# A change to a kernel

A Trainium2 kernel in Tile for eight cores. Each change is traced through the code before it is run; then its result is given, and at the end why.

## The inputs

From the reference program:

~~~python
D_MODEL = 1024
BATCH = 1
SEQ = 512
DEPTH = 1
N_HEADS_A = 8
HEAD_DIM = 64
Q_RANK = 256
KV_RANK = 128
N_IDX_HEADS = 8
IDX_DIM = 64
TOPK_MAX = 256
Q_BLOCK = 128
REL_BUCKETS = 32
REL_MAX_DIST = 128
CONV_CH = 256
CONV_WIDTH = 3
N_MEM = 256
N_MEM_HEADS = 4
MIX_A = N_HEADS_A * HEAD_DIM
MIX_C = N_MEM_HEADS * HEAD_DIM
MIX_WIDTH = MIX_A + CONV_CH + MIX_C
IN_SIZES = (Q_RANK, KV_RANK, IDX_DIM, N_IDX_HEADS, CONV_CH, CONV_CH, CONV_CH, MIX_C)
IN_COLS = Q_RANK + KV_RANK + IDX_DIM + N_IDX_HEADS + 3 * CONV_CH + MIX_C
N_EXPERTS = 64
N_GROUPS = 8
TOPK_GROUPS = 4
TOP_K = 8
D_EXPERT = 256
ROUTED_SCALE = 2.5
MOE_BLOCK = 256
ALPHA = (2.0 * DEPTH) ** 0.25
BETA = (8.0 * DEPTH) ** -0.25
LN_EPS = 1e-5
RMS_EPS = 1e-6
kernel_name = 'hybrid_dsa_shortconv_memxattn_moe_deepnorm'
_drawn_inputs = setup_float32
def setup_float32(seed: int = 0) -> dict:
    key = jax.random.key(0)
    ks = iter(jax.random.split(key, 32))
    L = DEPTH
    def nrm(shape, fan_in, scale=1.0):
        return jax.random.normal(next(ks), shape, jnp.float32) * (scale * fan_in ** -0.5)
    def gain(shape):
        return 1.0 + 0.05 * jax.random.normal(next(ks), shape, jnp.float32)
    def small(shape, s):
        return s * jax.random.normal(next(ks), shape, jnp.float32)
    return {
        'x': jax.random.normal(next(ks), (BATCH, SEQ, D_MODEL), jnp.float32),
        'mem': jax.random.normal(next(ks), (BATCH, N_MEM, D_MODEL), jnp.float32),
        'w_in': nrm((L, D_MODEL, IN_COLS), D_MODEL),
        'q_norm_g': gain((L, Q_RANK)),
        'kv_norm_g': gain((L, KV_RANK)),
        'w_uq': nrm((L, Q_RANK, N_HEADS_A, HEAD_DIM), Q_RANK),
        'w_uk': nrm((L, KV_RANK, N_HEADS_A, HEAD_DIM), KV_RANK),
        'w_uv': nrm((L, KV_RANK, N_HEADS_A, HEAD_DIM), KV_RANK, BETA),
        'w_qidx': nrm((L, Q_RANK, N_IDX_HEADS, IDX_DIM), Q_RANK),
        'rel_bias': small((REL_BUCKETS, N_HEADS_A), 0.5),
        'conv_w': nrm((L, CONV_WIDTH, CONV_CH), CONV_WIDTH),
        'w_mem_k': nrm((L, D_MODEL, MIX_C), D_MODEL),
        'w_mem_v': nrm((L, D_MODEL, MIX_C), D_MODEL, BETA),
        'w_out': nrm((L, MIX_WIDTH, D_MODEL), MIX_WIDTH, BETA),
        'ln1_g': gain((L, D_MODEL)),
        'ln1_b': small((L, D_MODEL), 0.02),
        'w_router': nrm((L, D_MODEL, N_EXPERTS), D_MODEL),
        'router_bias': small((L, N_EXPERTS), 0.01),
        'w_e_gate': nrm((L, N_EXPERTS, D_MODEL, D_EXPERT), D_MODEL),
        'w_e_up': nrm((L, N_EXPERTS, D_MODEL, D_EXPERT), D_MODEL),
        'w_e_down': nrm((L, N_EXPERTS, D_EXPERT, D_MODEL), D_EXPERT, BETA),
        'w_s_gate': nrm((L, D_MODEL, D_EXPERT), D_MODEL),
        'w_s_up': nrm((L, D_MODEL, D_EXPERT), D_MODEL),
        'w_s_down': nrm((L, D_EXPERT, D_MODEL), D_EXPERT, BETA),
        'ln2_g': gain((L, D_MODEL)),
        'ln2_b': small((L, D_MODEL), 0.02),
    }
def setup_float32(seed=0):
    import zlib
    import numpy as np
    out = dict(_drawn_inputs(seed))
    spreads = {}
    factors = {'kv_norm_g': 3.637, 'ln2_b': 2.812}
    for name, (base, spread) in spreads.items():
        noise = np.random.default_rng([zlib.crc32(name.encode()), seed]).standard_normal(out[name].shape)
        drawn = base * np.exp(spread * noise) if base else spread * noise
        out[name] = jnp.asarray(drawn.astype(out[name].dtype))
    for name, factor in factors.items():
        out[name] = (out[name] * factor).astype(out[name].dtype)
    return out
def setup_inputs():
    return {k: jnp.asarray(v).astype(jnp.bfloat16) for k, v in setup_float32(0).items()}
~~~

## The kernel

This version passes the check below. Parts that the changes do not touch are left out, as marked.

~~~python
import math
import numpy as np
import ml_dtypes
import concourse.bass as bass
from concourse import mybir
from concourse.kernels.custom_comms.mesh import tile_mesh_einops_device
BF = mybir.dt.bfloat16
F32 = mybir.dt.float32
FR = mybir.dt.float32r
U32 = mybir.dt.uint32
ACT = mybir.ActivationFunctionType
OP = mybir.AluOpType
AX = mybir.AxisListType
GROUPS = [list(range(8))]
ALPHA = 2.0 ** 0.25
NEG = -1.0e30
CAP = 96
def input_shard_spec():
    A = ("core_a", "core_b", "hbm")
    return {
        "x": (None, A, None),
        "w_e_gate": (None, A, None, None),
        "w_e_up": (None, A, None, None),
        "w_e_down": (None, A, None, None),
    }
def _bf(a):
    return np.ascontiguousarray(np.asarray(a, np.float32)).astype(ml_dtypes.bfloat16)
def _bucket_onehot():
    n = np.arange(512)
    nf = np.maximum(n.astype(np.float32), np.float32(1.0))
    large = 16 + (np.log(nf / np.float32(16)) / np.float32(math.log(8.0)) * np.float32(16)).astype(np.int32)
    large = np.minimum(large, 31)
    b = np.where(n < 16, n, large)
    oh = np.zeros((32, 512), np.float32)
    for i in range(512):
        oh[b[511 - i], i] = 1.0
    return oh
def kernel(tc, ins, outs):
    nc = tc.nc
    out = outs[0]
    I = ins
    eye = np.eye(128, dtype=np.float32)
    def const(name, arr):
        return nc.inline_tensor(arr, name=name)
    fl = np.zeros((128, 128), np.float32)
# ... lines 46 to 57 left out
    cm = np.tile(tiny[None], (64, 1))
# ... lines 59 to 70 left out
    c_iotas = const("c_iotas", _bf(np.tile(np.arange(CAP)[None], (64, 1))))
# ... lines 72 to 76 left out
    c_late = const("c_late", _bf(np.concatenate([triu_, info.reshape(128, 128), np.tile(np.arange(CAP)[None], (128, 1)), selm.reshape(128, 256)], 1)))
    NLATE = 128 + 128 + CAP + 256
    tbias = nc.dram_tensor("tbias_scratch", [8, 1024], BF)
    xall = nc.dram_tensor("xall_scratch", [512, 1024], BF)
    part = nc.dram_tensor("part_scratch", [640, 1024], BF)
# ... lines 82 to 84 left out
    with es:
        wp = es.enter_context(tc.sbuf_pool(name="wp", bufs=1))
        cp = es.enter_context(tc.sbuf_pool(name="cp", bufs=1))
        pb = es.enter_context(tc.psum_pool(name="pb", bufs=1))
        def ps(tag, shape, dt=F32, bufs=1):
            return pb.tile(shape, dt, name=tag, tag=tag, bufs=bufs)
        def after(dma, ins):
            tc.add_manual_dep(dma.ins, ins.ins.name, mybir.DependencyInfo(mybir.DependencyClass.Sync, mybir.DependencyReason.DATA), reason="prefetch behind the exchange")
        x_sb = cp.tile([64, 1024], BF, name="x_sb")
        nc.sync.dma_start(out=x_sb[:], in_=I["x"][0])
        id2 = cp.tile([128, 256], BF, name="id2")
# ... lines 96 to 98 left out
        winf = wp.tile([128, 12288], BF, name="winf", tag="A")
# ... lines 100 to 105 left out
        early = cp.tile([128, 320], BF, name="early")
        nc.sync.dma_start(out=early[:], in_=c_early[:, :])
        ident, flip, i2 = early[:, 0:128], early[:, 128:256], early[:, 256:320]
        gkv = cp.tile([128, 1], BF, name="gkv")
        nc.scalar.dma_start(out=gkv[:], in_=I["kv_norm_g"][0].rearrange("(p k) -> p k", k=1))
        gq = cp.tile([128, 2], BF, name="gq")
        nc.scalar.dma_start(out=gq[:], in_=I["q_norm_g"][0].rearrange("(k p) -> p k", p=128))
        relb = cp.tile([32, 8], BF, name="relb")
        nc.gpsimd.dma_start(out=relb[:], in_=I["rel_bias"][:, :])
        oh = ap_.tile([32, 512], BF, name="oh")
        nc.gpsimd.dma_start(out=oh[:], in_=c_oh[:, :])
        wqidx = ap_.tile([128, 2, 512], BF, name="wqidx")
        nc.sync.dma_start(out=wqidx[:], in_=I["w_qidx"][0].rearrange("(k p) h d -> p k (h d)", p=128))
        cmk = ap_.tile([64, 512], BF, name="cmk")
        nc.sync.dma_start(out=cmk[:], in_=c_cmask[:, bass.ds(448 - pid * 64, 512)])
        wuq = ap_.tile([128, 2, 512], BF, name="wuq")
        nc.sync.dma_start(out=wuq[:], in_=I["w_uq"][0].rearrange("(k p) h d -> p k (h d)", p=128))
        wuk = ap_.tile([128, 512], BF, name="wuk")
        nc.sync.dma_start(out=wuk[:], in_=I["w_uk"][0].rearrange("c h d -> c (h d)"))
        eps6 = cp.tile([128, 1], F32, name="eps6")
        nc.vector.memset(eps6[:], 1e-6)
        ones32 = cp.tile([128, 128], F32, name="ones32")
        nc.vector.memset(ones32[:], 1.0)
        tbl = cp.tile([128, 1], F32, name="tbl")
        nc.scalar.activation(tbl[:], eps6[:], ACT.Sqrt)
        mhalf = cp.tile([128, 1], F32, name="mhalf")
        nc.vector.memset(mhalf[:], -0.5)
        mone = cp.tile([128, 2], F32, name="mone")
        nc.vector.memset(mone[:], -1.0)
        zw = cp.tile([128, 512], BF, name="zw")
        nc.vector.memset(zw[:], 0.0)
        def warm(n, tag, dep=None, lhs=None, rhs=None):
            pw_ = ps(tag, [128, 512])
            for _ in range(n):
                m = nc.tensor.matmul(pw_[:], zw[:, 0:128] if lhs is None else lhs, zw[:] if rhs is None else rhs, start=True, stop=True)
                if dep is not None:
                    after(m, dep)
        warm(6, "b3")
        xT = cp.tile([128, 8, 128], BF, name="xT")
# ... lines 145 to 153 left out
        gqf = cp.tile([128, 2], F32, name="gqf")
        nc.vector.tensor_copy(gqf[:], gq[:])
        gkvf = cp.tile([128, 1], F32, name="gkvf")
        nc.vector.tensor_copy(gkvf[:], gkv[:])
        def proj(dst, c0, c1):
            for k in range(8):
                m = nc.tensor.matmul(dst, win[:, k, c0:c1], xT[:, k, 0:64], start=(k == 0), stop=(k == 7))
            return m
        p_kv = ps("s0", [128, 64])
        proj(p_kv[:], 256, 384)
        sq = ap_.tile([128, 3, 64], F32, name="sq")
# ... lines 165 to 174 left out
        payf = cp.tile([128, 128], F32, name="pay")
        pay = payf[:].bitcast(BF)
        rst = ap_.tile([128, 2, 64], F32, name="rst")
        nc.scalar.activation(rst[:, 1, :], p_ss[:], ACT.Sqrt, bias=eps6[:], scale=1.0 / 128)
        nc.vector.reciprocal(rst[:, 1, :], rst[:, 1, :])
        gate = nc.vector.scalar_tensor_tensor(payf[:, 0:64], p_kv[:], gkvf[:], rst[:, 1, :], op0=OP.mult, op1=OP.mult)
# ... lines 181 to 183 left out
        all1f = ap_.tile([128, 8, 128], F32, name="all1")
# ... lines 185 to 190 left out
        cqh = ap_.tile([128, 2, 64], BF, name="cqh")
        cql = ap_.tile([128, 2, 64], BF, name="cql")
# ... lines 193 to 197 left out
        q1 = ap_.tile([128, 4, 2, 64], BF, name="q1")
# ... lines 199 to 217 left out
        rcol = ap_.tile([128, 1], F32, name="rcol")
        nc.scalar.activation(rst[:, 0, :], p_s2[:], ACT.Sqrt, bias=eps6[:], scale=1.0 / 256)
        nc.scalar.activation(rcol[:], p_s3[:], ACT.Sqrt, bias=eps6[:], scale=1.0 / 256)
        wcol = ap_.tile([128, 4], F32, name="wcol")
# ... lines 222 to 224 left out
        wsel = ap_.tile([128, 2, 4, 64], BF, name="wsel")
# ... lines 226 to 228 left out
        ckb = ap_.tile([128, 512], BF, name="ckb")
        nc.gpsimd.tensor_copy(ckb[:].rearrange("p (a b) -> p a b", a=8), all1f[:, :, 0:64])
        ckl = ap_.tile([128, 512], BF, name="ckl")
        nc.gpsimd.tensor_tensor(ckl[:].rearrange("p (a b) -> p a b", a=8), all1f[:, :, 0:64], ckb[:].rearrange("p (a b) -> p a b", a=8), op=OP.subtract)
        rh = ap_.tile([128, 4, 512], BF, name="rh", tag="rh")
        rl = ap_.tile([128, 4, 512], BF, name="rl", tag="rl")
# ... lines 235 to 249 left out
        for j in range(4):
            for w, src in ((0, rh), (1, rh), (0, rl)):
                for h in range(2):
                    nc.tensor.matmul(p_sc[h][64 * h:64 * h + 64, :], wsel[:, w, j, :], src[:, j, 256 * h:256 * h + 256], start=False, stop=(j == 3 and src is rl))
        score = ap_.tile([128, 256], F32, name="score")
        nc.scalar.activation(score[0:64, :], p_sc[0][0:64, :], ACT.Copy, scale=rcol[0:64, :])
        score_done = nc.vector.tensor_scalar(score[64:128, :], p_sc[1][64:128, :], rcol[64:128, :], None, op0=OP.mult)
        tb = ap_.tile([8, 1024], BF, name="tb", tag="tb")
        nc.gpsimd.memset(tb[:, 512:1024], NEG)
        p_tb = ps("s3", [8, 512])
        with tc.issue_after(score_done.ins):
            nc.tensor.matmul(p_tb[:], relb[:], oh[:], start=True, stop=True)
        nc.scalar.copy(tb[:, 0:512], p_tb[:])
        pid_v = nc.gpsimd.partition_id()
        flight = []
        def bulk(out, in_, dep=None, limit=1600000):
            d = nc.sync.dma_start(out=out, in_=in_)
            after(d, dep or gate)
            n = 2 * math.prod(out.shape)
            left = limit - n
            for e, m in reversed(flight):
                left -= m
                if left < 0:
                    after(d, e)
                    break
            flight.append((d, n))
        cw = ap_.tile([128, 2, 3], BF, name="cw")
        for k in range(2):
            bulk(cw[:, k, :], I["conv_w"][0].rearrange("j (k p) -> p k j", p=128)[:, k, :])
        cwf = ap_.tile([128, 2, 3], F32, name="cwf")
        nc.gpsimd.tensor_copy(cwf[:], cw[:])
        bigb = wp.tile([128, 8192], BF, name="bigb", tag="B")
        memt = bigb[:, 0:2048].rearrange("p (a d) -> p a d", a=2)
        bulk(memt, I["mem"][0].rearrange("(a p) d -> p a d", p=128))
        wmk = bigb[:, 2048:4096].rearrange("p (k c) -> p k c", k=8)
        bulk(wmk, I["w_mem_k"][0].rearrange("(p k) c -> p k c", k=8))
        for h in range(4):
            bulk(win[:, 2 * h:2 * h + 2, 512:1480], win_d[:, 2 * h:2 * h + 2, 512:1480])
        wmv = bigb[:, 4096:6144].rearrange("p (k c) -> p k c", k=8)
        bulk(wmv, I["w_mem_v"][0].rearrange("(p k) c -> p k c", k=8))
        bulk(tbias[:, :], tb[:])
        mT = bigb[:, 6144:8192].rearrange("p (k c) -> p k c", k=8)
        xr = ap_.tile([128, 512], BF, name="xr")
        for h in range(2):
            bulk(xr[64 * h:64 * h + 64, :], I["x"][0][:, 512 * h:512 * h + 512])
        swap_ = cp.tile([128, 256], F32, name="swap")
        bulk(swap_[:], c_swap[:, :])
        swap, pair = swap_[:, 0:128], swap_[:, 128:256]
        bsk = ap_.tile([128, 4, 512], BF, name="bsk")
        for h in range(2):
            v = tbias[h:h + 1, bass.ds(448 - pid * 64, 512)]
            bulk(bsk[64 * h:64 * h + 64, :, :], bass.AP(v.tensor, v.offset, [[1, 64], [2048, 4], [1, 512]]))
        wuv = ap_.tile([128, 512], BF, name="wuv")
        bulk(wuv[:], I["w_uv"][0].rearrange("c h d -> c (h d)"))
        wout = ap_.tile([128, 8, 1024], BF, name="wout")
        wout_d = I["w_out"][0].rearrange("(k p) c -> p k c", p=128)
        for h in (2, 3, 0, 1):
            bulk(wout[:, 2 * h:2 * h + 2, :], wout_d[:, 2 * h:2 * h + 2, :])
        gbn = cp.tile([128, 2, 512], BF, name="gbn")
        for n, v in enumerate((I["ln1_g"][0], I["ln1_b"][0])):
            for h in range(2):
                bulk(gbn[64 * h:64 * h + 64, n, :], v[512 * h:512 * h + 512].partition_broadcast(64))
        wr = cp.tile([128, 8, 64], BF, name="wr")
        bulk(wr[:], I["w_router"][0].rearrange("(k p) c -> p k c", p=128))
        gb1 = cp.tile([128, 2, 8], BF, name="gb1")
        bulk(gb1[:, 0, :], I["ln1_g"][0].rearrange("(k p) -> p k", p=128))
        bulk(gb1[:, 1, :], I["ln1_b"][0].rearrange("(k p) -> p k", p=128))
        rb = cp.tile([64, 64], BF, name="rb")
        bulk(rb[:], I["router_bias"][0].partition_broadcast(64))
        late = cp.tile([128, NLATE], BF, name="late")
        bulk(late[:], c_late[:, :])
        triu = late[:, 0:128]
        info_t = late[:, 128:256].rearrange("p (a b c) -> p a b c", a=4, b=8)
        iotas = late[:, 256:256 + CAP]
        selt = late[:, 256 + CAP:NLATE].rearrange("p (a b) -> p a b", a=4)
        slotc = cp.tile([128, 2], F32, name="slotc")
        bulk(slotc[:], c_slot[:, :])
        zt = ap_.tile([128, 256], BF, name="zt")
        nc.gpsimd.memset(zt[:], 0.0)
        wg, wu, wd = [None] * 8, [None] * 8, [None] * 8
        def load_expert(e, w, dep=None, limit=1600000):
            wg[e] = w[:, 0:2048].rearrange("p (k h) -> p k h", k=8)
            wu[e] = w[:, 2048:4096].rearrange("p (k h) -> p k h", k=8)
            wd[e] = w[:, 4096:6144].rearrange("p (c d) -> p c d", c=2)
            bulk(wg[e], I["w_e_gate"][0, e].rearrange("(p k) h -> p k h", k=8), dep, limit)
            bulk(wu[e], I["w_e_up"][0, e].rearrange("(p k) h -> p k h", k=8), dep, limit)
            bulk(wd[e], I["w_e_down"][0, e].rearrange("(c p) d -> p c d", p=128), dep, limit)
        for a in range(4):
            bulk(part[128 * a:128 * a + 128, :].rearrange("p (c f) -> p c f", c=4), zt[:].unsqueeze(1).to_broadcast([128, 4, 256]))
        wsh = wp.tile([128, 6144], BF, name="wsh")
        wsg = wsh[:, 0:2048].rearrange("p (k h) -> p k h", k=8)
        wsu = wsh[:, 2048:4096].rearrange("p (k h) -> p k h", k=8)
        wsd = wsh[:, 4096:6144].rearrange("p (c d) -> p c d", c=2)
        wes = [wp.tile([128, 6144], BF, name="we%d" % e) for e in range(4)]
        load_expert(0, wes[0][:])
        bulk(wsg.rearrange("p (a k) h -> p a k h", a=2), I["w_s_gate"][0].rearrange("(a p k) h -> p a k h", a=2, k=4))
        bulk(wsu.rearrange("p (a k) h -> p a k h", a=2), I["w_s_up"][0].rearrange("(a p k) h -> p a k h", a=2, k=4))
        bulk(wsd, I["w_s_down"][0].rearrange("(c p) d -> p c d", p=128))
        load_expert(1, wes[1][:])
        tc.no_sync_barrier()
        left = ap_.tile([128, 256], F32, name="left")
        mine = ap_.tile([128, 128], F32, name="mine")
        rounds = []
        for it in range(16):
            m8 = mine[:, 8 * it:8 * it + 8]
            src = score if it == 0 else left
            rounds.append(nc.vector.max(out=m8, in_=src[:]))
            if it < 15:
                nc.vector.match_replace(out=left[:], in_to_replace=m8, in_values=src[:], imm_value=-3.0e38)
        p_q = ps("s1", [128, 4, 64])
        for j in range(4):
            for n, (k, t) in enumerate([(0, cqh), (1, cqh), (0, cql), (1, cql)]):
                nc.tensor.matmul(p_q[:, j, :], wuq[:, k, 128 * j:128 * j + 128], t[:, k, :], start=(n == 0), stop=(n == 3))
        qf = ap_.tile([128, 4, 64], F32, name="qf", tag="qt", bufs=1)
        nc.scalar.activation(qf[:], p_q[:], ACT.Copy, scale=0.125)
        qh = ap_.tile([128, 4, 64], BF, name="qh")
        nc.gpsimd.tensor_copy(qh[:], qf[:])
        ql = ap_.tile([128, 4, 64], BF, name="ql")
# ... lines 368 to 371 left out
        wukT = ap_.tile([128, 4, 128], BF, name="wukT")
        nc.scalar.copy(wukT[:], p_ut[:])
        qlat = ap_.tile([128, 4, 2, 64], FR, name="qlat")
        for h2 in range(2):
            p_ql = ps("s%d" % (1 + 2 * h2), [128, 4, 64])
            r = slice(64 * h2, 64 * h2 + 64)
            for j in range(4):
                nc.tensor.matmul(p_ql[:, j, :], wukT[r, j, :], qh[r, j, :], start=True, stop=False)
                nc.tensor.matmul(p_ql[:, j, :], wukT[r, j, :], ql[r, j, :], start=False, stop=True)
            qt = ap_.tile([128, 4, 64], F32, name="qt", tag="qt", bufs=1)
            nc.scalar.copy(qt[:], p_ql[:])
            nc.gpsimd.tensor_tensor(qlat[:, :, h2, :], qt[:], rst[:, 0, :].unsqueeze(1).to_broadcast([128, 4, 64]), op=OP.mult)
        warm(2, "b3")
        y = ap_.tile([128, 8, 2, 64], BF, name="y")
        for g in range(2):
# ... lines 387 to 390 left out
            nc.scalar.copy(mT[:, 4 * g:4 * g + 4, :], p[:])
        warm(3, "b3")
        p_r = ps("s3", [128, 8, 64])
        for c in range(8):
            pr_done = proj(p_r[:, c, :], 456 + 128 * c, 456 + 128 * c + 128)
        rest = ap_.tile([128, 8, 64], F32, name="rest")
        rest_done = nc.scalar.copy(rest[:], p_r[:])
        u = ap_.tile([128, 2, 66], F32, name="u")
        nc.gpsimd.tensor_tensor(u[:, :, 2:66], rest[:, 2:4, :], rest[:, 4:6, :], op=OP.mult)
        uh = ap_.tile([128, 4], F32, name="uh")
        nc.gpsimd.tensor_copy(uh[:].rearrange("p (a b) -> p a b", a=2), u[:, :, 64:66])
        halo = ap_.tile([128, 9, 4], F32, name="halo")
        nc.vector.memset(halo[:, 0, :], 0.0)
        tile_mesh_einops_device(tc, halo[:, 1:9, :], uh[:], repeat="R p f -> S p R f", replica_groups=GROUPS)
        qm = ap_.tile([128, 2, 64], BF, name="qm")
        qm_done = nc.scalar.activation(qm[:], rest[:, 6:8, :], ACT.Copy, scale=0.125)
        with tc.issue_after(qm_done.ins):
            nc.scalar.activation(tbl[:], score[:, 0:1], ACT.Exp, scale=0.0)
        ckr = ap_.tile([128, 512], FR, name="ckr")
        nc.scalar.copy(ckr[:].rearrange("p (a b) -> p a b", a=8), all1f[:, :, 0:64])
        with tc.issue_after(pr_done.ins):
            kT = ap_.tile([128, 2, 256], BF, name="kT")
# ... lines 413 to 417 left out
            vm = ap_.tile([128, 2, 256], BF, name="vm")
# ... lines 419 to 423 left out
        pm = ap_.tile([128, 2, 256], BF, name="pm")
        mx = ap_.tile([128, 2], F32, name="mx")
        sm = ap_.tile([128, 2], F32, name="sm")
# ... lines 427 to 432 left out
        yb = ap_.tile([128, 2, 2, 64], F32, name="yb")
# ... lines 434 to 441 left out
        xa = ap_.tile([128, 512], F32, name="xa", tag="xa")
        with tc.issue_after(conv_done.ins):
            nc.gpsimd.tensor_scalar(xa[:], xr[:], ALPHA, None, op0=OP.mult)
        p_out = ps("s2", [128, 512])
        def out_proj(cs):
            for c in cs:
                for n in range(2):
                    for h in range(2):
                        m = nc.tensor.matmul(p_out[64 * h:64 * h + 64, :], y[:, c, n, :], wout[:, c, 512 * h:512 * h + 512], start=(c == 4 and n == 0), stop=(c == 3 and n == 1))
            return m
        with tc.issue_after(conv_done.ins):
            wrf = ap_.tile([128, 8, 64], F32, name="wrf", tag="rlo", bufs=1)
            nc.gpsimd.tensor_tensor(wrf[:], wr[:], gb1[:, 0, :].unsqueeze(2).to_broadcast([128, 8, 64]), op=OP.mult)
            wrg = cp.tile([128, 2, 8, 64], BF, name="wrg")
            nc.gpsimd.tensor_copy(wrg[:, 0, :, :], wrf[:])
            nc.gpsimd.tensor_tensor(wrg[:, 1, :, :], wrf[:], wrg[:, 0, :, :], op=OP.subtract)
        pe_ = ap_.tile([128, 4, 512], BF, name="pe_", tag="rh")
        nmx = ap_.tile([128, 4], F32, name="nmx")
        sma = ap_.tile([128, 4], F32, name="sma")
# ... lines 461 to 465 left out
        with tc.issue_after(pre_done.ins):
            p_ot = ps("s0", [128, 128])
            nc.tensor.matmul(p_ot[:], swap, mine[:], start=True, stop=True)
            cand = ap_.tile([128, 129], F32, name="cand")
# ... lines 470 to 472 left out
            thr = ap_.tile([128, 1], F32, name="thr")
            nc.vector.tensor_reduce(thr[:], cand[:], axis=AX.X, op=OP.max)
            mneg = ap_.tile([128, 256], BF, name="mneg")
            nc.vector.tensor_scalar(mneg[:], score[:], thr[:], NEG, op0=OP.is_lt, op1=OP.mult)
        for j in range(4):
# ... lines 478 to 483 left out
            norm_done = nc.vector.tensor_scalar(pe_[:, j, :], pe_[:, j, :], sma[:, j:j + 1], None, op0=OP.mult)
        with tc.issue_after(logit_done.ins):
            pr45 = out_proj((4, 5))
        with tc.issue_after(pr45.ins):
# ... lines 488 to 490 left out
            ckt = ap_.tile([128, 2, 4, 128], BF, name="ckt")
# ... lines 492 to 495 left out
            nc.scalar.copy(ckt[:, 1, :, :], p_ct[:])
        with tc.issue_after(nmx_done.ins):
            nc.vector.tensor_reduce(mx[:], p_ml[:], axis=AX.X, op=OP.max, negate=True)
        for c in range(2):
          with tc.issue_after(exp_done.ins):
            nc.scalar.activation(pm[:, c, :], p_ml[:, c, :], ACT.Exp, bias=mx[:, c:c + 1], accum_out=sm[:, c:c + 1])
        with tc.issue_after(norm_done.ins):
            nc.vector.reciprocal(sm[:], sm[:])
        for c in range(2):
            nc.gpsimd.tensor_scalar(pm[:, c, :], pm[:, c, :], sm[:, c:c + 1], None, op0=OP.mult)
        pT = ap_.tile([128, 4, 512], BF, name="pT", tag="rl")
        for t in range(4):
            p = ps("b%d" % t, [128, 4, 128], BF)
            for j in range(4):
                with tc.issue_after(pr45.ins):
                    nc.tensor.transpose(p[:, j, :], pe_[:, j, 128 * t:128 * t + 128], ident)
            if t % 2:
# ... lines 513 to 516 left out
        for t in range(4):
            for n in range(2):
                av_done = nc.tensor.matmul(p_av[:].rearrange("p a b c -> p (a b c)"), ckt[:, n, t, :], pT[:, t, :], start=(t == 0 and n == 0), stop=(t == 3 and n == 1))
        with tc.issue_after(av_done.ins):
            warm(3, "b3")
            p = ps("b0", [128, 2, 2, 128], BF)
            for a in range(2):
                for c in range(2):
                    nc.tensor.transpose(p[:, a, c, :], pm[:, c, 128 * a:128 * a + 128], ident)
            pmT = ap_.tile([128, 2, 2, 128], BF, name="pmT")
# ... lines 527 to 534 left out
            ycf = ap_.tile([128, 2, 64], F32, name="ycf")
            nc.scalar.copy(ycf[:], p[:])
            yc_done = nc.gpsimd.tensor_tensor(y[:, 6:8, 1, :], ycf[:], y[:, 6:8, 0, :], op=OP.subtract)
        olh = ap_.tile([128, 4, 2, 64], BF, name="olh")
        nc.scalar.copy(olh[:], p_av[:])
        oll = ap_.tile([128, 4, 2, 64], BF, name="oll")
        nc.vector.tensor_tensor(oll[:].rearrange("p a b c -> p (a b c)"), p_av[:].rearrange("p a b c -> p (a b c)"), olh[:].rearrange("p a b c -> p (a b c)"), op=OP.subtract)
        p = ps("s1", [128, 4, 64])
        for j in range(4):
            for h2 in range(2):
                hd = (2 * j + h2) * 64
                nc.tensor.matmul(p[64 * h2:64 * h2 + 64, j, :], wuv[:, hd:hd + 64], olh[:, j, h2, :], start=True, stop=False)
                nc.tensor.matmul(p[64 * h2:64 * h2 + 64, j, :], wuv[:, hd:hd + 64], oll[:, j, h2, :], start=False, stop=True)
        nc.scalar.copy(y[:, 0:4, 0, :], p[:])
        nc.vector.tensor_tensor(y[:, 0:4, 1, :], p[:], y[:, 0:4, 0, :], op=OP.subtract)
        out_proj((6, 7, 0, 1, 2, 3))
        st = cp.tile([128, 8], F32, name="st")
        rr = ap_.tile([128, 512], F32, name="rr", tag="rh")
        ln_sum = nc.vector.scalar_tensor_tensor(rr[:], p_out[:], 1.0, xa[:], op0=OP.mult, op1=OP.add, accum_out=st[:, 0:1])
        rc = ap_.tile([128, 512], F32, name="rc", tag="rl")
        ln_sq = nc.scalar.activation(rc[:], rr[:], ACT.Square, accum_out=st[:, 1:2])
        p_st = ps("s1", [128, 2])
        nc.tensor.matmul(p_st[:], pair, st[:, 0:2], start=True, stop=True)
        warm(4, "b3", ln_sq)
        nc.vector.tensor_scalar(st[:, 2:3], p_st[:, 0:1], -1.0 / 1024, None, op0=OP.mult)
        nc.vector.tensor_scalar(st[:, 3:4], p_st[:, 0:1], 1.0 / 1024, None, op0=OP.mult)
        nc.vector.tensor_scalar(st[:, 4:5], p_st[:, 1:2], 1.0 / 1024, 1e-5, op0=OP.mult, op1=OP.add)
        nc.vector.scalar_tensor_tensor(st[:, 5:6], st[:, 3:4], st[:, 2:3], st[:, 4:5], op0=OP.mult, op1=OP.add)
        nc.gpsimd.tensor_tensor(st[:, 6:7], st[:, 5:6], mhalf[:], op=OP.pow)
        nc.vector.tensor_scalar(rc[:], rr[:], st[:, 2:3], None, op0=OP.add)
        xn = ap_.tile([128, 2, 512], BF, name="xn")
        xg1 = ap_.tile([128, 512], F32, name="xg1", tag="rh")
        x1h = cp.tile([128, 512], BF, name="x1h")
        nc.scalar.activation(xn[:, 0, :], rc[:], ACT.Copy, scale=st[:, 6:7])
        nc.vector.scalar_tensor_tensor(xg1[:], rc[:], st[:, 6:7], gbn[:, 0, :], op0=OP.mult, op1=OP.mult)
        nc.vector.tensor_tensor(x1h[:], xg1[:], gbn[:, 1, :], op=OP.add)
        nc.vector.scalar_tensor_tensor(xn[:, 1, :], rc[:], st[:, 6:7], xn[:, 0, :], op0=OP.mult, op1=OP.subtract)
        gall = cp.tile([64, 8, 8], BF, name="gall")
        cc_ctx = tc.collective(replica_groups=GROUPS, shared_outs=[xall[:, :], gall[:]], sems=2)
        cc = cc_ctx.__enter__()
        sem_x, sem_g = cc.sems
        inc_x = 0
        for h in range(2):
            inc_x += cc.remote_dma_broadcast_einops(xall[:, 512 * h:512 * h + 512], x1h[64 * h:64 * h + 64, :], remote_sem=sem_x, repeat="R p f -> S (R p) f")
        xnT = cp.tile([128, 2, 4, 128], BF, name="xnT")
        for n in range(2):
# ... lines 581 to 583 left out
            if n == 0:
                nc.scalar.copy(xnT[:, n, :, :], p[:])
            else:
                nc.vector.tensor_copy(xnT[:, n, :, :], p[:])
        p = ps("s0", [64, 64])
        for k in range(8):
            nc.tensor.matmul(p[:], gb1[:, 1, k:k + 1].to_broadcast([128, 64]), wr[:, k, :], start=(k == 0), stop=False)
        for a, b in ((0, 0), (0, 1), (1, 0)):
            for k in range(8):
                nc.tensor.matmul(p[:], xnT[:, a, k % 4, 64 * (k // 4):64 * (k // 4) + 64], wrg[:, b, k, :], start=False, stop=(a == 1 and k == 7))
        sg = cp.tile([64, 64], F32, name="sg")
        nc.scalar.activation(sg[:], p[:], ACT.Tanh, scale=0.5)
        nc.vector.tensor_scalar(sg[:], sg[:], 0.5, 0.5, op0=OP.mult, op1=OP.add)
        sc = cp.tile([64, 8, 8], F32, name="sc")
        scf = sc[:].rearrange("p a b -> p (a b)")
        nc.vector.tensor_tensor(scf, sg[:], rb[:], op=OP.add)
        t8 = cp.tile([64, 8, 8], F32, name="t8")
        for g in range(8):
            nc.vector.max(out=t8[:, g, :], in_=sc[:, g, :])
        gs = cp.tile([64, 8], F32, name="gs")
        nc.vector.tensor_tensor(gs[:], t8[:, :, 0], t8[:, :, 1], op=OP.add)
        gs8 = cp.tile([64, 8], F32, name="gs8")
        nc.vector.max(out=gs8[:], in_=gs[:])
        gm = cp.tile([64, 8], F32, name="gm")
        nc.vector.tensor_scalar(gm[:], gs[:], gs8[:, 3:4], NEG, op0=OP.is_lt, op1=OP.mult)
        nc.vector.tensor_tensor(sc[:], sc[:], gm[:].unsqueeze(2).to_broadcast([64, 8, 8]), op=OP.add)
        e8 = cp.tile([64, 8], F32, name="e8")
        nc.vector.max(out=e8[:], in_=scf)
        gt = cp.tile([64, 64], F32, name="gt")
        gsum = cp.tile([64, 2], F32, name="gsum")
        nc.vector.scalar_tensor_tensor(gt[:], scf, e8[:, 7:8], sg[:], op0=OP.is_ge, op1=OP.mult, accum_out=gsum[:, 0:1])
        nc.vector.reciprocal(gsum[:, 1:2], gsum[:, 0:1])
        gtb = cp.tile([64, 64], BF, name="gtb")
        gtb_done = nc.vector.tensor_scalar(gtb[:], gt[:], gsum[:, 1:2], 2.5, op0=OP.mult, op1=OP.mult)
        inc_g = cc.remote_dma_broadcast_einops(gall[:], gtb[:].rearrange("p (s e) -> p s e", s=8), remote_sem=sem_g, rearrange="R p S e -> S p R e")
        cc.wait_inc(sem_x, inc_x, acquire=[xall[:, :]])
        cc.wait_inc(sem_g, inc_g, acquire=[gall[:]])
        cc_ctx.__exit__(None, None, None)
        x1 = cp.tile([128, 512], F32, name="x1")
        nc.gpsimd.tensor_tensor(x1[:], xg1[:], gbn[:, 1, :], op=OP.add)
        es_a.close()
        mp = es.enter_context(tc.sbuf_pool(name="mp", bufs=1, reuse_waits="tile"))
        def glu(dst, pg, pu, shape, tag):
            th = mp.tile(shape, F32, name="th" + tag, tag="th" + tag, bufs=2)
            nc.scalar.activation(th[:], pg, ACT.Tanh, scale=0.5)
            nc.vector.scalar_tensor_tensor(th[:], th[:], 1.0, pg, op0=OP.add, op1=OP.mult)
            nc.vector.scalar_tensor_tensor(dst, th[:], 0.5, pu, op0=OP.mult, op1=OP.mult)
        with tc.issue_after(gtb_done.ins):
            x1T = mp.tile([128, 4, 128], BF, name="x1T")
            p = ps("b2", [128, 4, 128], BF)
            for c in range(4):
                nc.tensor.transpose(p[:, c, :], x1h[:, c::4], ident)
            nc.scalar.copy(x1T[:], p[:])
            p_g = ps("b3", [128, 2, 2, 64])
            for n, w in enumerate((wsg, wsu)):
                for c in range(2):
                    for k in range(8):
                        nc.tensor.matmul(p_g[:, n, c, :], w[:, k, 128 * c:128 * c + 128], x1T[:, k % 4, 64 * (k // 4):64 * (k // 4) + 64], start=(k == 0), stop=(k == 7))
            hs = mp.tile([128, 2, 64], BF, name="hs")
            glu(hs[:], p_g[:, 0, :, :], p_g[:, 1, :, :], [128, 2, 64], "s")
            bse = mp.tile([128, 512], F32, name="bse")
            p_sh = ps("b1", [128, 512])
            for h in range(2):
                for c in range(2):
                    nc.tensor.matmul(p_sh[64 * h:64 * h + 64, :], hs[:, c, :], wsd[:, c, 512 * h:512 * h + 512], start=(c == 0), stop=(c == 1))
        onesb = mp.tile([128, 128], BF, name="onesb")
        nc.gpsimd.memset(onesb[:], 1.0)
        g2t = mp.tile([128, 4, 8], BF, name="g2t")
        nc.scalar.copy(g2t[64:128, :, :], gall[:, 1::2, :])
        nc.vector.tensor_copy(g2t[0:64, :, :], gall[:, 0::2, :])
        msk = mp.tile([128, 4, 8], BF, name="msk")
        gdone = nc.vector.tensor_scalar(msk[:], g2t[:], 0.0, None, op0=OP.is_gt)
        p = ps("s0", [128, 4, 8])
        nc.tensor.matmul(p[:], triu, msk[:], start=True, stop=False)
        for j in range(1, 4):
            nc.tensor.matmul(p[:, j:4, :], onesb[:], msk[:, 0:4 - j, :], start=False, stop=(j == 3))
        off = mp.tile([128, 4, 8], F32, name="off")
        nc.vector.tensor_scalar(off[:], msk[:], -1024.0, 1024.0, op0=OP.mult, op1=OP.add)
        nc.scalar.copy(info_t[:, :, :, 2], g2t[:])
        rnkf = mp.tile([128, 4, 8], F32, name="rnkf")
        nc.vector.tensor_tensor(rnkf[:], off[:], p[:], op=OP.add)
        gat = {}
        def dispatch(es_, rk):
            n = len(es_)
            p_ix = ps("s%d" % (es_[0] % 2), [CAP, n, 4])
            for i, e in enumerate(es_):
                oneh = mp.tile([128, 4, CAP], BF, name="oneh", tag="oneh", bufs=3)
                for r in range(4):
                    nc.vector.tensor_scalar(oneh[:, r, :], iotas, rk[:, r, e:e + 1], None, op0=OP.is_equal)
                for r in range(4):
                    nc.tensor.matmul(p_ix[:, i, :], oneh[:, r, :], info_t[:, r, e, :], start=(r == 0), stop=False)
                    nc.tensor.matmul(p_ix[:, i, 0:1], oneh[:, r, :], info_t[:, r, e, 1:2], start=False, stop=(r == 3))
            ug = mp.tile([CAP, n], U32, name="ug", tag="ug%d" % n, bufs=4)
            nc.vector.tensor_copy(ug[:], p_ix[:, :, 0])
            f = mp.tile([CAP, n, 4], F32, name="idxf", tag="idxf%d" % n, bufs=4)
            nc.scalar.copy(f[:], p_ix[:])
            us = mp.tile([CAP, n], U32, name="us", tag="us%d" % n, bufs=4)
            fs = mp.tile([CAP, n], F32, name="idxs", tag="idxs%d" % n, bufs=4)
            nc.gpsimd.tensor_scalar(fs[:], f[:, :, 3], slotc[0:CAP, 0:1], slotc[0:CAP, 1:2], op0=OP.mult, op1=OP.add)
            nc.gpsimd.tensor_tensor(fs[:], fs[:], f[:, :, 0], op=OP.add)
            nc.gpsimd.tensor_copy(us[:], fs[:])
            res = []
            for i, e in enumerate(es_):
                x = mp.tile([CAP, 1024], BF, name="xg", tag="xg", bufs=4)
                gat[e] = nc.gpsimd.indirect_dma_start(out=x[:], out_offset=None, in_=xall[:, :], in_offset=bass.IndirectOffsetOnAxis(ap=ug[:, i:i + 1], axis=0))
                res.append((e, x, us[:, i:i + 1], f[:, i, 2:3]))
            return res
        last = {}
        def expert(e, xg, sidx, gate):
            p = ps("b%d" % (e % 2), [128, 8, CAP], BF)
            for k in range(8):
                nc.tensor.transpose(p[:, k, :], xg[:, k::8], ident[0:CAP, 0:CAP])
            xgT = mp.tile([128, 8, CAP], BF, name="xgT", tag="xgT", bufs=2)
            nc.scalar.copy(xgT[:, 0:4, :], p[:, 0:4, :])
            nc.vector.tensor_copy(xgT[:, 4:8, :], p[:, 4:8, :])
            p_g = ps("b%d" % (2 + e % 2), [128, 2, 2, CAP])
            for n, w in enumerate((wg, wu)):
                for c in range(2):
                    for k in range(8):
                        nc.tensor.matmul(p_g[:, n, c, :], w[e][:, k, 128 * c:128 * c + 128], xgT[:, k, :], start=(k == 0), stop=(k == 7))
            hT = mp.tile([128, 2, CAP], BF, name="hT", tag="hT", bufs=2)
            glu(hT[:], p_g[:, 0, :, :], p_g[:, 1, :, :], [128, 2, CAP], "e")
            ye = mp.tile([CAP, 1024], BF, name="ye", tag="ye", bufs=2)
            for h in range(2):
                p = ps("s%d" % (2 + h), [CAP, 512])
                for c in range(2):
                    nc.tensor.matmul(p[:], hT[:, c, :], wd[e][:, c, 512 * h:512 * h + 512], start=(c == 0), stop=(c == 1))
                if h == 0:
                    nc.scalar.activation(ye[:, 0:512], p[:], ACT.Copy, scale=gate)
                else:
                    nc.vector.tensor_scalar(ye[:, 512:1024], p[:], gate, None, op0=OP.mult)
            last["s"] = nc.gpsimd.indirect_dma_start(out=part[:, :], out_offset=bass.IndirectOffsetOnAxis(ap=sidx, axis=0), in_=ye[:], in_offset=None, compute_op=OP.add)
        todo = []
        for g in ([0], [1], [2, 3]):
            todo += dispatch(g, rnkf)
        with tc.issue_after(gat[1].ins):
            nc.vector.scalar_tensor_tensor(bse[:], x1[:], ALPHA, p_sh[:], op0=OP.mult, op1=OP.add)
        load_expert(2, wes[2][:], gat[1], 1100000)
        load_expert(3, wes[3][:], gat[1], 1100000)
        we4 = mp.tile([128, 6144], BF, name="we4")
        load_expert(4, we4[:], gat[1], 1100000)
        bigb = wp.tile([128, 6144], BF, name="we5", tag="B")
        load_expert(5, bigb[:], gat[3], 1100000)
        expert(*todo[0])
        todo += dispatch([4, 5], rnkf)
        expert(*todo[1])
        todo += dispatch([6, 7], rnkf)
        p_cnt = ps("s1", [128, 8])
        for r in range(4):
            nc.tensor.matmul(p_cnt[:], onesb[:], msk[:, r, :], start=(r == 0), stop=(r == 3))
        ovf = mp.tile([128, 9], F32, name="ovf")
        nc.vector.tensor_copy(ovf[:, 0:8], p_cnt[:])
        nc.vector.tensor_reduce(ovf[:, 8:9], p_cnt[:], axis=AX.X, op=OP.max)
        ovu = mp.tile([128, 9], U32, name="ovu")
        nc.vector.tensor_copy(ovu[:], ovf[:])
        winf = wp.tile([128, 12288], BF, name="we67", tag="A")
        load_expert(6, winf[:, 0:6144], gat[3], 1100000)
        load_expert(7, winf[:, 6144:12288], gat[3], 1100000)
        gb2 = cp.tile([128, 2, 512], BF, name="gb2")
        for n, v in enumerate((I["ln2_g"][0], I["ln2_b"][0])):
            for h in range(2):
                bulk(gb2[64 * h:64 * h + 64, n, :], v[512 * h:512 * h + 512].partition_broadcast(64), gat[3], 1100000)
        for t in todo[2:]:
            expert(*t)
        warm(8, "b3", last["s"])
        over = nc.values_load(ovu[0:1, 8:9], min_val=0, max_val=512)
        with tc.If(over > CAP):
            for e in range(8):
                cnt_e = nc.values_load(ovu[0:1, e:e + 1], min_val=0, max_val=512)
                for c in range(1, -(-512 // CAP)):
                    with tc.If(cnt_e > CAP * c):
                        rkc = mp.tile([128, 4, 8], F32, name="rkc", tag="rkc")
                        nc.vector.tensor_scalar(rkc[:], rnkf[:], float(-CAP * c), None, op0=OP.add)
                        for t in dispatch([e], rkc):
                            expert(*t)
        rcv = mp.tile([128, 4, 1024], BF, name="rcv")
        with tc.collective(replica_groups=GROUPS, shared_outs=[rcv[:]], sems=2) as co:
            incs = [co.remote_dma_broadcast_einops(rcv[:, :, 512 * h:512 * h + 512], part[0:512, 512 * h:512 * h + 512].rearrange("(s t) f -> s t f", t=4), remote_sem=co.sems[h], rearrange="R (S i) t f -> S (R i) t f") for h in range(2)]
            for h in range(2):
                co.wait_inc(co.sems[h], incs[h], acquire=[rcv[:, :, 512 * h:512 * h + 512]])
        st2 = mp.tile([128, 8], F32, name="st2")
        r2 = mp.tile([128, 512], F32, name="r2")
        p = ps("s0", [128, 512])
        for h in range(2):
            for t in range(4):
                nc.tensor.matmul(p[64 * h:64 * h + 64, :], selt[:, t, :], rcv[:, t, 512 * h:512 * h + 512], start=(t == 0), stop=(t == 3))
        nc.vector.scalar_tensor_tensor(r2[:], p[:], 1.0, bse[:], op0=OP.mult, op1=OP.add, accum_out=st2[:, 0:1])
        t2 = mp.tile([128, 512], F32, name="t2")
        nc.scalar.activation(t2[:], r2[:], ACT.Square, accum_out=st2[:, 1:2])
# ... lines 773 to 775 left out
        nc.vector.tensor_scalar(st2[:, 3:4], p_st[:, 0:1], 1.0 / 1024, None, op0=OP.mult)
        nc.vector.tensor_scalar(st2[:, 4:5], p_st[:, 1:2], 1.0 / 1024, 1e-5, op0=OP.mult, op1=OP.add)
        nc.vector.scalar_tensor_tensor(st2[:, 5:6], st2[:, 3:4], st2[:, 2:3], st2[:, 4:5], op0=OP.mult, op1=OP.add)
        nc.gpsimd.tensor_tensor(st2[:, 6:7], st2[:, 5:6], mhalf[:], op=OP.pow)
        nc.vector.scalar_tensor_tensor(t2[:], r2[:], st2[:, 2:3], gb2[:, 0, :], op0=OP.add, op1=OP.mult)
        ob = [mp.tile([128, 256], BF, name="ob%d" % c) for c in range(2)]
        oall = [mp.tile([128, 8, 256], BF, name="oall%d" % c) for c in range(2)]
        with tc.collective(replica_groups=GROUPS, shared_outs=[o[:] for o in oall], sems=2) as co:
            for c in range(2):
                cs = slice(256 * c, 256 * c + 256)
                nc.vector.scalar_tensor_tensor(ob[c][:], t2[:, cs], st2[:, 6:7], gb2[:, 1, cs], op0=OP.mult, op1=OP.add)
            incs = [co.remote_dma_broadcast_einops(oall[c][:], ob[c][:], remote_sem=co.sems[c], repeat="R p f -> S p R f") for c in range(2)]
            for c in range(2):
# ... lines 789 to 794 left out
~~~

## The check

Each version is built for the chip and then run in the instruction-level simulator with its race detector on. The run must end, and the outputs must be finite and agree with the reference within bounds. A version can fail by a data race, a semaphore race, a deadlock, NaN or inf, wrong values, a read of memory that it has not written, or a refusal by the build. The simulator fills memory that was never written with NaN and refuses most reads of bytes that still belong to an earlier tile. Tile gives a tile its slot at its first write; tiles of one tag take their slots in the order in which the code first writes them, while other ready work may be reordered; a deadlock over slots is found when the kernel is built. The race detector takes semaphore waits and drains, with what follows from them, as order. Queue order serves between TensorE's matmuls and transposes, except in the row-tile case below; on another engine it does not order a compute instruction's write after an earlier compute instruction's read, whatever the distance. It also counts as data races, when nothing orders them, two engines on one PSUM bank and 32-partition quadrant, reads included; two matmuls from different row tiles of one tiling mode into one bank and quadrant; and two Pool instructions in which different Q7 cores both read or both write the same 16 partitions, the cores being counted from each operand's start partition. A wait on an engine's compute instruction covers its earlier compute instructions. Most reads of SBUF or PSUM bytes last written under another tensor's name are refused, padding included.

## Change 1, to the kernel above

~~~diff
--- before.py
+++ after.py
@@ -327,14 +327,15 @@
         zt = ap_.tile([128, 256], BF, name="zt")
         nc.gpsimd.memset(zt[:], 0.0)
         wg, wu, wd = [None] * 8, [None] * 8, [None] * 8
-        def load_expert(e, w, dep=None, limit=1600000):
+        def load_expert(e, w, deps=(None, None, None), limit=1600000):
             wg[e] = w[:, 0:2048].rearrange("p (k h) -> p k h", k=8)
             wu[e] = w[:, 2048:4096].rearrange("p (k h) -> p k h", k=8)
             wd[e] = w[:, 4096:6144].rearrange("p (c d) -> p c d", c=2)
-            bulk(wg[e], I["w_e_gate"][0, e].rearrange("(p k) h -> p k h", k=8), dep, limit)
-            bulk(wu[e], I["w_e_up"][0, e].rearrange("(p k) h -> p k h", k=8), dep, limit)
-            bulk(wd[e], I["w_e_down"][0, e].rearrange("(c p) d -> p c d", p=128), dep, limit)
-        for a in range(4):
+            parts = ((wg[e], I["w_e_gate"][0, e].rearrange("(p k) h -> p k h", k=8)), (wu[e], I["w_e_up"][0, e].rearrange("(p k) h -> p k h", k=8)), (wd[e], I["w_e_down"][0, e].rearrange("(c p) d -> p c d", p=128)))
+            for (t, src), dep in zip(parts, deps):
+                if dep != "later":
+                    bulk(t, src, dep, limit)
+        for a in range(5):
             bulk(part[128 * a:128 * a + 128, :].rearrange("p (c f) -> p c f", c=4), zt[:].unsqueeze(1).to_broadcast([128, 4, 256]))
         wsh = wp.tile([128, 6144], BF, name="wsh")
         wsg = wsh[:, 0:2048].rearrange("p (k h) -> p k h", k=8)
@@ -346,6 +347,7 @@
         bulk(wsu.rearrange("p (a k) h -> p a k h", a=2), I["w_s_up"][0].rearrange("(a p k) h -> p a k h", a=2, k=4))
         bulk(wsd, I["w_s_down"][0].rearrange("(c p) d -> p c d", p=128))
         load_expert(1, wes[1][:])
+        load_expert(2, wes[2][:], (None, "later", "later"))
         tc.no_sync_barrier()
         left = ap_.tile([128, 256], F32, name="left")
         mine = ap_.tile([128, 128], F32, name="mine")
@@ -567,7 +569,7 @@
         x1h = cp.tile([128, 512], BF, name="x1h")
         nc.scalar.activation(xn[:, 0, :], rc[:], ACT.Copy, scale=st[:, 6:7])
         nc.vector.scalar_tensor_tensor(xg1[:], rc[:], st[:, 6:7], gbn[:, 0, :], op0=OP.mult, op1=OP.mult)
-        nc.vector.tensor_tensor(x1h[:], xg1[:], gbn[:, 1, :], op=OP.add)
+        x1h_done = nc.vector.tensor_tensor(x1h[:], xg1[:], gbn[:, 1, :], op=OP.add)
         nc.vector.scalar_tensor_tensor(xn[:, 1, :], rc[:], st[:, 6:7], xn[:, 0, :], op0=OP.mult, op1=OP.subtract)
         gall = cp.tile([64, 8, 8], BF, name="gall")
         cc_ctx = tc.collective(replica_groups=GROUPS, shared_outs=[xall[:, :], gall[:]], sems=2)
@@ -590,7 +592,7 @@
             nc.tensor.matmul(p[:], gb1[:, 1, k:k + 1].to_broadcast([128, 64]), wr[:, k, :], start=(k == 0), stop=False)
         for a, b in ((0, 0), (0, 1), (1, 0)):
             for k in range(8):
-                nc.tensor.matmul(p[:], xnT[:, a, k % 4, 64 * (k // 4):64 * (k // 4) + 64], wrg[:, b, k, :], start=False, stop=(a == 1 and k == 7))
+                rt_done = nc.tensor.matmul(p[:], xnT[:, a, k % 4, 64 * (k // 4):64 * (k // 4) + 64], wrg[:, b, k, :], start=False, stop=(a == 1 and k == 7))
         sg = cp.tile([64, 64], F32, name="sg")
         nc.scalar.activation(sg[:], p[:], ACT.Tanh, scale=0.5)
         nc.vector.tensor_scalar(sg[:], sg[:], 0.5, 0.5, op0=OP.mult, op1=OP.add)
@@ -616,6 +618,8 @@
         gtb = cp.tile([64, 64], BF, name="gtb")
         gtb_done = nc.vector.tensor_scalar(gtb[:], gt[:], gsum[:, 1:2], 2.5, op0=OP.mult, op1=OP.mult)
         inc_g = cc.remote_dma_broadcast_einops(gall[:], gtb[:].rearrange("p (s e) -> p s e", s=8), remote_sem=sem_g, rearrange="R p S e -> S p R e")
+        load_expert(2, wes[2][:], ("later", x1h_done, gtb_done), 1100000)
+        load_expert(3, wes[3][:], (gtb_done, "later", "later"), 1100000)
         cc.wait_inc(sem_x, inc_x, acquire=[xall[:, :]])
         cc.wait_inc(sem_g, inc_g, acquire=[gall[:]])
         cc_ctx.__exit__(None, None, None)
@@ -628,7 +632,7 @@
             nc.scalar.activation(th[:], pg, ACT.Tanh, scale=0.5)
             nc.vector.scalar_tensor_tensor(th[:], th[:], 1.0, pg, op0=OP.add, op1=OP.mult)
             nc.vector.scalar_tensor_tensor(dst, th[:], 0.5, pu, op0=OP.mult, op1=OP.mult)
-        with tc.issue_after(gtb_done.ins):
+        with tc.issue_after(rt_done.ins):
             x1T = mp.tile([128, 4, 128], BF, name="x1T")
             p = ps("b2", [128, 4, 128], BF)
             for c in range(4):
@@ -640,7 +644,8 @@
                     for k in range(8):
                         nc.tensor.matmul(p_g[:, n, c, :], w[:, k, 128 * c:128 * c + 128], x1T[:, k % 4, 64 * (k // 4):64 * (k // 4) + 64], start=(k == 0), stop=(k == 7))
             hs = mp.tile([128, 2, 64], BF, name="hs")
-            glu(hs[:], p_g[:, 0, :, :], p_g[:, 1, :, :], [128, 2, 64], "s")
+            with tc.issue_after(gtb_done.ins):
+                glu(hs[:], p_g[:, 0, :, :], p_g[:, 1, :, :], [128, 2, 64], "s")
             bse = mp.tile([128, 512], F32, name="bse")
             p_sh = ps("b1", [128, 512])
             for h in range(2):
@@ -689,7 +694,7 @@
                 res.append((e, x, us[:, i:i + 1], f[:, i, 2:3]))
             return res
         last = {}
-        def expert(e, xg, sidx, gate):
+        def expert(e, xg, sidx, gate, keep=False):
             p = ps("b%d" % (e % 2), [128, 8, CAP], BF)
             for k in range(8):
                 nc.tensor.transpose(p[:, k, :], xg[:, k::8], ident[0:CAP, 0:CAP])
@@ -703,6 +708,8 @@
                         nc.tensor.matmul(p_g[:, n, c, :], w[e][:, k, 128 * c:128 * c + 128], xgT[:, k, :], start=(k == 0), stop=(k == 7))
             hT = mp.tile([128, 2, CAP], BF, name="hT", tag="hT", bufs=2)
             glu(hT[:], p_g[:, 0, :, :], p_g[:, 1, :, :], [128, 2, CAP], "e")
+            if keep:
+                warm(4, "b%d" % (e % 2))
             ye = mp.tile([CAP, 1024], BF, name="ye", tag="ye", bufs=2)
             for h in range(2):
                 p = ps("s%d" % (2 + h), [CAP, 512])
@@ -718,12 +725,11 @@
             todo += dispatch(g, rnkf)
         with tc.issue_after(gat[1].ins):
             nc.vector.scalar_tensor_tensor(bse[:], x1[:], ALPHA, p_sh[:], op0=OP.mult, op1=OP.add)
-        load_expert(2, wes[2][:], gat[1], 1100000)
-        load_expert(3, wes[3][:], gat[1], 1100000)
+        load_expert(3, wes[3][:], ("later", gdone, gat[1]), 1100000)
         we4 = mp.tile([128, 6144], BF, name="we4")
-        load_expert(4, we4[:], gat[1], 1100000)
+        load_expert(4, we4[:], (gat[1],) * 3, 1100000)
         bigb = wp.tile([128, 6144], BF, name="we5", tag="B")
-        load_expert(5, bigb[:], gat[3], 1100000)
+        load_expert(5, bigb[:], (gat[3],) * 3, 1100000)
         expert(*todo[0])
         todo += dispatch([4, 5], rnkf)
         expert(*todo[1])
@@ -736,15 +742,15 @@
         nc.vector.tensor_reduce(ovf[:, 8:9], p_cnt[:], axis=AX.X, op=OP.max)
         ovu = mp.tile([128, 9], U32, name="ovu")
         nc.vector.tensor_copy(ovu[:], ovf[:])
-        winf = wp.tile([128, 12288], BF, name="we67", tag="A")
-        load_expert(6, winf[:, 0:6144], gat[3], 1100000)
-        load_expert(7, winf[:, 6144:12288], gat[3], 1100000)
         gb2 = cp.tile([128, 2, 512], BF, name="gb2")
         for n, v in enumerate((I["ln2_g"][0], I["ln2_b"][0])):
             for h in range(2):
                 bulk(gb2[64 * h:64 * h + 64, n, :], v[512 * h:512 * h + 512].partition_broadcast(64), gat[3], 1100000)
+        winf = wp.tile([128, 12288], BF, name="we67", tag="A")
+        load_expert(6, winf[:, 0:6144], (gat[3],) * 3, 1100000)
+        load_expert(7, winf[:, 6144:12288], (gat[3],) * 3, 1100000)
         for t in todo[2:]:
-            expert(*t)
+            expert(*t, keep=t[0] == 7)
         warm(8, "b3", last["s"])
         over = nc.values_load(ovu[0:1, 8:9], min_val=0, max_val=512)
         with tc.If(over > CAP):
~~~

### Trace

1. The diff, in its order.
 - `load_expert` takes `deps`, a triple, and skips any part whose dep is `"later"`; it touches `wg/wu/wd[e]` and DMAs into the wp tiles (for expert 4, into the `mp` tile `we4`).
 - The zeroing loop over `part` goes from `range(4)` to `range(5)`; it touches DRAM rows 512..639.
 - The gate weights of expert 2 are loaded before `tc.no_sync_barrier()`, into `wes[2]` columns 0:2048.
 - Handles `x1h_done` and `rt_done` are named.
 - Inside the first collective, the up and down weights of expert 2 and the gate weights of expert 3 are loaded.
 - The shared expert block is ordered behind `rt_done` instead of `gtb_done`; its `glu` alone is nested under `gtb_done`. Banks b2, b3, b1.
 - `expert` gains `keep`; if set, `warm(4, "b%d" % (e % 2))` runs after `glu`.
 - The late calls lose expert 2, keep two parts of expert 3, and pass triples for 4 and 5.
 - `gb2` loads move ahead of the `we67` loads, tag A; the last loop passes `keep=t[0] == 7`.

2. Is every weight part written exactly once under the right view? `zip(parts, deps)` pairs gate, up, down.
 - Experts 0 and 1 use the default three `None`s: all three parts, each with `dep or gate`.
 - Expert 2, first call `(None, "later", "later")`: gate only. Second call `("later", x1h_done, gtb_done)`: up and down.
 - Expert 3, first call `(gtb_done, "later", "later")`: gate. Second `("later", gdone, gat[1])`: up and down.
 - Experts 4 to 7: a single handle times three.
 So 3 parts for each of 8 experts. The second call rebuilds the views from the same `wes[2][:]`, so the columns 0:2048, 2048:4096, 4096:6144 are disjoint and under one tile. Python names: `parts` does not shadow `part`, and the inner `dep` and `src` are local. A handle compared with a string is unequal, so it reaches `bulk`. `gate` inside `bulk` is the closure's vector instruction, not the parameter of `expert`. Every weight read in `expert(2)` and `expert(3)` comes after all three DMAs in the code, so Tile orders them as ordinary read-after-write.

3. Are the five zero writes in bounds? `part` is `[640, 1024]`; a = 0 writes rows 0..127, a = 2 writes 256..383, a = 4 writes 512..639. The destination view is [128, 4, 256], each element named once; the zero-step repeat is in the source only, which the Trainium skill's DMA page allows. These rows are never read by the last exchange, which takes `part[0:512, ...]`, but the accumulating scatter may target them. The scatter reads its destination and writes later, by the same page, so it must follow the zeroing. The scatter's `out=part[:, :]` covers all rows, so Tile records a write-after-write dependency on all five. `zt` is written by the Pool memset before any of them.

4. Does an early first write of `wes[2]` and `wes[3]` collide with another tile? A slot is given at first write, and that now falls while `ap_` is still open. The tiles belong to `wp`, opened before `cp` and never closed before the end; each has its own name, "we2" and "we3", and so its own tag with one buffer. `mp` takes over the area freed by `es_a.close()`, not that of `wp`. The wp tile set is unchanged: A 24,576 bytes, B 16,384, wsh 12,288, four experts at 12,288 each. Nothing else holds those slots, so the early DMA needs no release. No growth, no sum needed.

5. Can the manual dependencies form a cycle? `bulk` adds edges from the new DMA to its `dep` and to one earlier entry of `flight`.
 - Up of expert 2, n = 2*128*2048 = 524,288, limit 1,100,000: left = 575,712; the previous entry, gate of expert 2, leaves 51,424; the one before, down of expert 1, goes negative, so the edge points there.
 - Down of expert 2: previous are its up and gate parts; edge to gate.
 - Gate of expert 3: edge to up of expert 2.
 - Up of expert 3: edge to down of expert 2; its `gdone` exists by then, since `gdone = ...` stands before `dispatch`.
 All targets precede the DMA in the code. The graph stays acyclic.

6. Could the SP queue stall the exchange? DMAs wait on the issuing sequencer, so a load waiting for `gtb_done` can hold later SP work. `gtb_done` depends on the router matmuls, `rb`, `gb1` and `sg`, all local and loaded before the barrier; it does not read `gall` or `xall`. The broadcast of `gall` needs the same `gtb`. The load behind `gdone` comes after `wait_inc` of `sem_g` in the code, and every core's contribution to `sem_g` was already queued ahead of it. No core needs a peer in order to reach its own send. The new loads touch neither `xall` nor `gall`, and increment neither `sem_x` nor `sem_g`, so `inc_x` and `inc_g` are still met only by their broadcasts.

7. What does the move to `rt_done` release? `issue_after` adds edges on the engine of its instruction only: formerly the vector engine, hence the two vector operations of `glu`. These still have `gtb_done` through the nested block. The TensorE transposes and matmuls newly get `rt_done`, an earlier TensorE matmul; the edge points backwards. Data: the transposes read `x1h`, in `cp`, written at `x1h_done`; `x1T` is an `mp` tile and waits by `reuse_waits="tile"` for the earlier tenants' readers. `rt_done` ends as the last trip a = 1, k = 7, the group's stop. Banks: b2, b3, b1 take one-buffer tags and each new tile waits for the release of the former one.

8. Is a TensorE stall possible in that block? The `p_sh` matmuls wait for `hs`, which waits for vector work behind `gtb_done`; that in turn needs `rt_done` and not `p_sh`. Later TensorE work on `msk` waits for `gall`, whose send follows `gtb`. `bse` reads `p_sh` after `gat[1]`; `gat[1]` needs `xall` and bank s tags, not b1. Expert 1 then takes b1 after `bse` has released it. The chain ends.

9. Does `warm(4, "b1")` hit live data? For `t[0]` = 2 to 6, `keep` is false; only e = 7 warms, and 7 % 2 = 1. Bank b1 holds the transposes `p` [128, 8, 96] BF, 1,536 bytes; they are read by the ScalarE copy of 0:4 and the VectorE copy of 4:8. The `pw_` tile [128, 512] F32 is 2,048 bytes, one bank, of the same tag, so its first write waits for both copies. A matmul racing a reader there would be a PSUM collision by the Trainium skill's PSUM page; the tag's release wait excludes it. `p_g` sits in b3 and `p` of the outputs in s2, s3, so no shared bank. `zw` was memset at the start in `cp`, and its operands are the same bf16 128 by 512 shape used by the other warm calls.

10. Is the next b1 tenant safe? It is the overflow path's `expert(1)`, `expert(3)`, ... with `keep=False`; its tile waits on TensorE's warm matmuls, which are themselves earlier on TensorE. `warm(8, "b3", last["s"])` still follows the reads of `p_g` by `glu`. Closed by the one-buffer tags.

11. The swap of `gb2` and `we67`: `gb2` lives in `cp` and is read only near the end, at `t2`. `we67` takes tag A after `winf`, whose last reader is `proj` of `p_r`, far earlier. Tag order is winf then we67 as before. `expert(6)` and `expert(7)` follow the loads in the code. The flight edges from `we67` now point at `gb2` or `we5` loads, both earlier.

12. Weighing. No fault was met. The values computed are unchanged: the same weights, the same matmuls, with four extra products into a bank nobody reads. The riskiest new access is the write of `pw_` into b1 while expert 7's transposes are read by two engines; the line `pw_ = ps(tag, [128, 512])` with `bufs=1` puts it behind those reads. Second is the set of loads placed inside the open collective, which depend only on local vector work. The forecast is a pass, with the rest of the doubt on how the builder treats plain DMAs within that context.

Verdict before the run: it passes the check (chance of passing: 88 in 100).

### Result

The version passed the check.

## Why change 1 passed

A near version produced NaN or inf:

~~~text
concourse.bass_interp.WorkerFailure: Worker process crashed during simulation: 1 (exit code 1), 4 (exit code 1)
Worker 1 raised bass_rust.NonfiniteError: part_scratch has 32768 nan elements, 100%
(The other workers' errors are in this exception's `raised`, and on stderr.)
~~~

From that version to this one:

~~~diff
--- before.py
+++ after.py
@@ -336,4 +336,6 @@
                 if dep != "later":
                     bulk(t, src, dep, limit)
+        for a in range(5):
+            bulk(part[128 * a:128 * a + 128, :].rearrange("p (c f) -> p c f", c=4), zt[:].unsqueeze(1).to_broadcast([128, 4, 256]))
         wsh = wp.tile([128, 6144], BF, name="wsh")
         wsg = wsh[:, 0:2048].rearrange("p (k h) -> p k h", k=8)
~~~

The output sum rests on `part` holding zeros before the experts add to it. `compute_op=OP.add` makes each scatter read its destination rows and add, so rows never zeroed stay as they were filled. The exchange into `rcv` sends `part[0:512, ...]` whole, including rows that no token reached.

The loop `for a in range(5)` with `bulk(part[128 * a:128 * a + 128, :]...)` closes this: a = 0 to 3 write rows 0 to 511, a = 4 writes 512 to 639, the 640 rows of `part`. Tile orders the scatters after these writes through the shared tensor.

The near version lacks just these two lines and stopped with `part_scratch has 32768 nan elements, 100%`. The count fits one receiver's slice of the exchange: 16 × 4 rows × 512 columns = 32768; a scatter of `ye` covers 96 × 1024 = 98304. So the read that raised is likely the `part[0:512, 512 * h:512 * h + 512]` source. The rule that unwritten memory is NaN comes from the check; that an accumulate reads its destination comes from the Trainium skill's DMA page.

The fifth trip alone, rows 512 to 639, is not what this run tests. No run here shows anything of a chip.

The trace in hindsight. The forecast was right. Step 3 decided it: it covers the five zero writes and puts the scatters behind them, though step 12 ranks the b1 warm-up as riskiest and the near run points at the zeroing.

Step 11 is false twice. `gb2` is "read only near the end, at `t2`": `ob` also reads `gb2[:, 1, cs]`. "The flight edges from `we67` now point at `gb2` or `we5` loads": only gate 6 (to `we5` down) and up 6 (to the last `gb2`) do; down 6, gate 7, up 7 and down 7 point at gate 6, up 6, down 6 and gate 7. All are earlier, so nothing cycles.

Step 12 says the loads "depend only on local vector work"; step 5's `flight` edges to earlier loads also hold them.

Step 3 calls the exchange of `part` the last one; a later one sends `ob`. Step 6 counts `sg` among what is loaded before the barrier, but `sg` is computed after it. Its "No core needs a peer in order to reach its own send" leaves out the earlier exchanges, such as the one into `halo`, that come before `x1h` and `gtb`; they wait for nothing in this change, so no cycle follows. Step 8 says that `bse` reads `p_sh` after `gat[1]`, but by step 7's own rule `tc.issue_after(gat[1].ins)` puts no edge on `bse`, a VectorE instruction, since `gat[1]` is issued from Pool. A missing edge cannot close a cycle.

The pass settles the doubt about plain DMAs inside the open collective.

To carry over. When a change rewrites the region around a loop that zeroes a scratch tensor, check that every row that an accumulating scatter or a later whole-range exchange reads is still zeroed first.
